# A change to a kernel

A Trainium2 kernel in raw Bass. Each change is traced through the code before it is run; then its result is given, and at the end why.

## The inputs

From the reference program:

~~~python
D_MODEL = 2048
BATCH = 1
SEQ = 256
DEPTH = 2
PLE_DIM = 256
RET_WIDTH = D_MODEL // 2
RET_HEADS = 4
RET_HEAD_DIM = RET_WIDTH // RET_HEADS
RET_CHUNK = 128
RET_ROT_BASE = 10000.0
ATT_HEAD_DIM = 64
ATT_WIDTH = D_MODEL - RET_WIDTH
ATT_HEADS = ATT_WIDTH // ATT_HEAD_DIM
ATT_KV_HEADS = ATT_HEADS // 8
KV_WIDTH = ATT_KV_HEADS * ATT_HEAD_DIM
WINDOW = 128
ROPE_THETA = 10000.0
MIX_WIDTH = RET_WIDTH + ATT_WIDTH
SPLIT_SIZES = [RET_WIDTH, RET_WIDTH, RET_WIDTH, RET_WIDTH, ATT_WIDTH, KV_WIDTH, KV_WIDTH]
IN_WIDTH = sum(SPLIT_SIZES)
SPLIT_POINTS = np.cumsum(SPLIT_SIZES)[:-1].tolist()
D_FF = 5632
CONV_WIDTH = 3
LN_EPS = 1e-5
GN_EPS = 1e-6
DEEPNORM_ALPHA = (2 * DEPTH) ** 0.25
DEEPNORM_BETA = (8 * DEPTH) ** -0.25
kernel_name = "hybrid_retention_swa_sink_deepnorm"
F32 = jnp.float32
~~~

The reference program's inputs, by name, type and shape:

~~~text
x: float32 [1, 256, 2048]
p: float32 [2, 1, 256, 256]
positions: int32 [1, 256]
w_in: float32 [2, 2048, 5376]
w_out: float32 [2, 2048, 2048]
ret_norm_g: float32 [2, 1024]
ret_norm_b: float32 [2, 1024]
attn_sinks: float32 [2, 16]
ln1_g: float32 [2, 2048]
ln1_b: float32 [2, 2048]
w_ffn_up: float32 [2, 2048, 11264]
ffn_conv_w: float32 [2, 3, 11264]
ffn_conv_b: float32 [2, 11264]
w_ffn_down: float32 [2, 5632, 2048]
ln2_g: float32 [2, 2048]
ln2_b: float32 [2, 2048]
w_ple_gate: float32 [2, 2048, 2048]
b_ple_gate: float32 [2, 2048]
w_ple_proj: float32 [2, 256, 2048]
~~~

## The kernel

This version passes the check below. Parts that the changes do not touch are left out, as marked.

~~~python
from contextlib import ExitStack, contextmanager
import numpy as np
import concourse.bass as bass
from concourse import mybir
F32 = mybir.dt.float32
F32R = mybir.dt.float32r
I32 = mybir.dt.int32
ALU = mybir.AluOpType
ACT = mybir.ActivationFunctionType
AX_X = mybir.AxisListType.X
P = 128
D_MODEL, SEQ, DEPTH, PLE_DIM = 2048, 256, 2, 256
D_FF = 5632
M = SEQ // P
KD = D_MODEL // P
RET_HEADS, RET_DIM = 4, 256
RET_WIDTH = RET_HEADS * RET_DIM
ATT_HEADS, ATT_KV, ATT_DIM = 16, 2, 64
ATT_WIDTH = ATT_HEADS * ATT_DIM
RQ, RK, RV, RG, AQ = (n * RET_WIDTH for n in range(5))
AK = AQ + ATT_WIDTH
AV = AK + ATT_KV * ATT_DIM
IN_WIDTH = AV + ATT_KV * ATT_DIM
FREQS = RET_DIM // 2 + ATT_DIM // 2
ALPHA = float((2 * DEPTH) ** 0.25)
LN_EPS, GN_EPS = 1e-5, 1e-6
MASKED = -3.0e38
PANEL = 2048
RAW_SLOTS, SPLIT_SLOTS = 4, 2
BANK = 512
FF_GROUP = 4
FF_GROUPS = D_FF // P // FF_GROUP
KFF = D_FF // P
KV_PANELS = 2
IN_LOOPS, IN_BODY = AK // 1024, 8
OUT_PANELS = KD
PLE_PANELS = PLE_DIM // P
UP_BODY = 8
GATE_PANELS = KD
KV_AT = 0
# ... lines 41 to 56 stand in the diff
    def __init__(self, eng, sem):
        self.eng, self.sem, self.base, self.n = eng, sem, 0, 0
    def __call__(self, instruction):
# ... lines 60 to 63 left out
    def loop(self, count, links):
        base, first = self.base, self.n
        with self.eng.Fori(0, count) as i:
            self.base = base + i * links
# ... lines 68 to 73 stand in the diff
def angle_parts(value, lowest_bits):
    parts = []
    for bit in lowest_bits:
# ... lines 77 to 84 left out
def build(nc, a, out):
    with ExitStack() as ctx:
        def sb(name, shape, dt=F32):
            return ctx.enter_context(nc.sbuf_tensor(name, shape, dt))
        def sem(name):
            return ctx.enter_context(nc.semaphore(name))
        xt = sb("xt", [P, M, D_MODEL])
        work = sb("work", [P, KFF * SEQ])
        xT_hi = sb("xT_hi", [P, KD, SEQ], F32R)
        xT_lo = sb("xT_lo", [P, KD, SEQ], F32R)
        pT_hi = sb("pT_hi", [P, PLE_PANELS, SEQ], F32R)
        pT_lo = sb("pT_lo", [P, PLE_PANELS, SEQ], F32R)
        raw = sb("raw", [P, RAW_SLOTS, PANEL])
        w_hi = sb("w_hi", [P, SPLIT_SLOTS, PANEL], F32R)
        w_lo = sb("w_lo", [P, SPLIT_SLOTS, PANEL], F32R)
        vec = sb("vec", [P, 2, D_MODEL])
# ... lines 101 to 111 left out
        proj = work[:, 0:M * IN_WIDTH].rearrange("p (m c) -> p m c", m=M)
# ... lines 113 to 117 left out
        p_tok = scratch[:, 0:M * PLE_DIM].rearrange("p (m c) -> p m c", m=M)
# ... lines 119 to 130 left out
        ple = scratch[:, 0:4096].rearrange("p (m c) -> p m c", m=M)
        tmp = [scratch[:, 4096:5120], scratch[:, 5120:6144]]
        conv_rows = scratch[:, 4096:4608].rearrange("p (k c) -> p k c", k=4)
        conv = scratch[:, 6144:6144 + 4 * 2 * KFF].rearrange("p (k c) -> p k c", k=4)
        stats = small[:, 0:48].rearrange("p (m s) -> p m s", m=M)
        moments = small[:, 48:52].rearrange("p (m s) -> p m s", m=M)
        rstd = small[:, 52:54]
# ... lines 138 to 144 left out
        conv_group = small[:, 0:32].rearrange("p (k h c) -> p k h c", k=4, h=2)
        ps = ctx.enter_context(nc.psum_tensor("ps", [P, 8, BANK], F32))
# ... lines 147 to 149 left out
        panels_used = sem("panels_used")
# ... lines 151 to 156 left out
        ln_vec_loaded = sem("ln_vec_loaded")
        ple_vec_loaded = sem("ple_vec_loaded")
# ... lines 159 to 162 left out
        x_normed = sem("x_normed")
        transposed = sem("transposed")
        xT_hi_done = sem("xT_hi_done")
        xT_lo_done = sem("xT_lo_done")
        proj_copied = sem("proj_copied")
# ... lines 168 to 191 left out
        sums_taken = sem("sums_taken")
        ln_var = sem("ln_var")
        ln_std = sem("ln_std")
        ple_copied = sem("ple_copied")
        conv_transposed = sem("conv_transposed")
        conv_copied = sem("conv_copied")
        conv_begun = sem("conv_begun")
        conv_group_set = sem("conv_group_set")
# ... lines 200 to 206 stand in the diff
        g_hi = sem("g_hi")
        g_split = sem("g_split")
        waits_met = sem("waits_met")
        act_step = sem("act_step")
        dve_step = sem("dve_step")
        def stand_alone(eng):
            eng.sem_inc(waits_met, 1)
        block = ctx.enter_context(nc.Block())
        @block.sync
        def _(sp):
            def load(l, at, i, step, src, shape):
                s = at % RAW_SLOTS
                k, w = shape
                sp.wait_ge(panels_split, layered(l, PANELS, at + 1) + i * step)
                sp.dma_start(raw[:, s, :].rearrange("p (k w) -> p k w", k=k),
                             src.rearrange("(k p) w -> p k w", p=P)).then_inc(raw_arrived[s], 16)
            sp.dma_start(xt[:, :, :], a["x"][0].rearrange("(m p) c -> p m c", p=P)).then_inc(x_loaded, 16)
            with sp.Fori(0, DEPTH) as l:
                for n in range(KV_PANELS):
                    load(l, KV_AT + n, 0, 0, a["w_in"][l, n * 1024:(n + 1) * 1024, AK:IN_WIDTH], (8, 256))
                with sp.Fori(0, IN_LOOPS) as i:
                    for j in range(IN_BODY):
                        load(l, IN_AT + j, i, IN_BODY,
                             a["w_in"][l, (j % 4) * 512:(j % 4 + 1) * 512, bass.ds(i * 1024 + (j // 4) * 512, 512)],
                             (4, 512))
                for n in range(OUT_PANELS):
# ... lines 233 to 249 stand in the diff
        def _(pool):
            for dst, src in ((ident, "c_ident"), (band, "c_band"), (causal, "c_causal")):
                pool.dma_start(dst[:, :], a[src]).then_inc(consts_loaded, 16)
# ... lines 253 to 255 left out
                               a["positions"][0, m * P:(m + 1) * P].rearrange("(p o) -> p o", o=1)).then_inc(freq_loaded, 16)
            pool.dma_start(freq, a["c_freq"].to_broadcast([P, FREQS])).then_inc(freq_loaded, 16)
            def everywhere(dst, row, signal):
# ... lines 259 to 265 stand in the diff
                everywhere(vec[:, 0, 0:RET_WIDTH], a["ret_norm_g"][bass.ds(l, 1), :], ret_vec_loaded)
                everywhere(vec[:, 0, RET_WIDTH:], a["ret_norm_b"][bass.ds(l, 1), :], ret_vec_loaded)
                everywhere(vec[:, 1, :], a["ln1_g"][bass.ds(l, 1), :], ln_vec_loaded)
# ... lines 269 to 283 stand in the diff
        @block.scalar
        def _(act):
            link = Chain(act, act_step)
            def split(l, at, i=0, step=0):
                act.wait_ge(raw_arrived[at % RAW_SLOTS],
                            (layered(l, PANELS // RAW_SLOTS, at // RAW_SLOTS + 1) + i * (step // RAW_SLOTS)) * 16)
                act.wait_ge(panels_used, layered(l, PANELS, at + 1) + i * step)
                nc.scalar.copy(w_hi[:, at % SPLIT_SLOTS, :], raw[:, at % RAW_SLOTS, :]).then_inc(hi_split, 1)
            def used(l, n):
                return layered(l, PANELS, n + SPLIT_SLOTS)
            def take_transposed(l, first):
                for b in range(XT_BANKS):
                    act.wait_ge(transposed, layered(l, T_BANKS, first + b + 1))
                    nc.scalar.copy(xT_hi[:, 2 * b:2 * b + 2, :].rearrange("p k t -> p (k t)"),
                                   ps[:, b, :]).then_inc(xT_hi_done, 1)
            def norm_root(l, first):
                for m in range(M):
                    act.wait_ge(ln_var, layered(l, 2 * M, first + m + 1))
                    nc.scalar.activation(rstd[:, m:m + 1], rstd[:, m:m + 1], ACT.Sqrt).then_inc(ln_std, 1)
            act.sem_inc(proj_copied, 1)
            act.wait_ge(angles_reduced, 2)
            nc.scalar.activation(sine[:, :, :], angle, ACT.Sin)
            nc.scalar.activation(cosine[:, :, :], fine_k, ACT.Sin).then_inc(tables_made, 1)
# ... lines 307 to 319 stand in the diff
                            split(l, IN_AT + j + 1, i, IN_BODY)
# ... lines 321 to 327 stand in the diff
                    act.wait_ge(qk_transposed, layered(l, QK_BANKS, n + 1))
                    nc.scalar.copy(dst[n].rearrange("p c t -> p (c t)"), ps[:, n % 8, :]).then_inc(qk_copied, 1)
                def exponentials(n):
                    u, keys = n % 2, P * (1 + n // 4)
                    act.wait_ge(max_done, layered(l, UNITS, n + 1))
# ... lines 333 to 336 left out
                def take_probsT(n):
                    u, kc = n % 2, 1 + n // 4
                    act.wait_ge(probsT_done, layered(l, UNITS, n + 1))
                    for b in range(2):
                        nc.scalar.copy(
                            probsT[u][:, 2 * b:2 * b + 2, 0:kc * P],
                            ps[:, 4 + b, :].rearrange("p (h k) -> p h k", h=2)[:, :, 0:kc * P]).then_inc(probsT_copied, 1)
                def take_attention(n):
                    m, quad = n // 4, n % 4
                    act.wait_ge(att_done, layered(l, UNITS, n + 1))
# ... lines 347 to 355 left out
                for h in range(RET_HEADS):
                    act.wait_ge(ret_scores_done, layered(l, RET_HEADS, h + 1))
                    nc.scalar.copy(scoresT[h % 2][:, 256:384], ps[:, h % 2, 256:384]).then_inc(ret_cross_copied, 1)
                    act.wait_ge(ret_done, layered(l, RET_HEADS, h + 1))
                    nc.scalar.copy(ret_y[:, :, h * 256:(h + 1) * 256],
                                   ps[:, 2 + h % 2, :].rearrange("p (m c) -> p m c", m=M)).then_inc(ret_copied, 1)
                nc.scalar.activation(ret_sig, proj[:, :, RG:AQ], ACT.Sigmoid).then_inc(ret_sigmoid, 1)
                act.wait_ge(ret_var, layered(l, 1, 1))
                nc.scalar.activation(ret_rstd, ret_rstd, ACT.Sqrt).then_inc(ret_std, 1)
                for b in range(4):
                    act.wait_ge(ret_transposed, layered(l, 4, b + 1))
                    nc.scalar.copy(xT_hi[:, 2 * b:2 * b + 2, :].rearrange("p k t -> p (k t)"),
# ... lines 368 to 415 stand in the diff
            link = Chain(dve, dve_step)
            tt, ts, stt = nc.vector.tensor_tensor, nc.vector.tensor_scalar, nc.vector.scalar_tensor_tensor
            def used(l, n):
                return layered(l, PANELS, n + SPLIT_SLOTS)
            def split(l, at, i=0, step=0):
                dve.wait_ge(hi_split, layered(l, PANELS, at + 1) + i * step)
                tt(w_lo[:, at % SPLIT_SLOTS, :], raw[:, at % RAW_SLOTS, :],
                   w_hi[:, at % SPLIT_SLOTS, :].bitcast(F32), ALU.subtract).then_inc(panels_split, 1)
            def take_transposed(l, first):
                for b in range(XT_BANKS):
                    dve.wait_ge(xT_hi_done, layered(l, T_BANKS, first + b + 1))
# ... lines 427 to 452 stand in the diff
                cos = cosine[:, m, table:table + half].unsqueeze(1).to_broadcast([P, n, half])
                sin = sine[:, m, table:table + half].unsqueeze(1).to_broadcast([P, n, half])
                x1_sin = rot_a[:, 0:n * half].rearrange("p (h f) -> p h f", h=n)
# ... lines 456 to 459 left out
                link(tt(x2, x2, cos, ALU.mult))
                tt(x1, x1, x2_sin, ALU.subtract)
                link(tt(x2, x2, x1_sin, ALU.add))
# ... lines 463 to 469 stand in the diff
                last = ts(angle[:, m, :], freq, position_f[:, m:m + 1], None, ALU.mult)
            link(last)
            def turns(dst, src, turn):
# ... lines 473 to 485 left out
            link(ts(angle, angle, pi, -pi, ALU.min, ALU.max))
            link(stt(fine_k, angle, -1.0, angle, ALU.mult, ALU.max))
            ts(fine_k, fine_k, -1.0, float(np.pi / 2), ALU.mult, ALU.add).then_inc(angles_reduced, 2)
# ... lines 489 to 495 stand in the diff
                    split(l, KV_AT + n + 1)
                stand_alone(dve)
                with dve.Fori(0, IN_LOOPS) as i:
# ... lines 499 to 502 left out
                dve.wait_ge(proj_copied, layered(l, COPIES, COPIES + 1))
# ... lines 504 to 540 left out
                def take_attention(n):
                    m, quad = n // 4, n % 4
                    dve.wait_ge(att_hi, layered(l, UNITS, n + 1))
                    part = (slice(None), slice(8 + 2 * quad, 10 + 2 * quad), slice(m * P, (m + 1) * P))
# ... lines 545 to 566 left out
                ts(ret_rstd, ret_moments[:, :, :, 1], GN_EPS, None, ALU.add).then_inc(ret_var, 1)
# ... lines 568 to 579 left out
                tt(ret_y, ret_y, ret_sig, ALU.mult).then_inc(ret_gated, 1)
                for b in range(4):
                    dve.wait_ge(ret_hi, layered(l, 4, b + 1))
                    tt(xT_lo[:, 2 * b:2 * b + 2, :].rearrange("p k t -> p (k t)"), ps[:, 4 + b, :],
                       xT_hi[:, 2 * b:2 * b + 2, :].rearrange("p k t -> p (k t)").bitcast(F32),
# ... lines 585 to 699 stand in the diff
                        for j in range(4):
# ... lines 701 to 707 stand in the diff
                           [[k_twice[:, m, kv, :, :].rearrange("p e d -> p (e d)") for m in range(M)]
                            for kv in range(ATT_KV)],
                           [[proj[:, m, c * P:(c + 1) * P] for m in range(M)] for c in range(16)]]
# ... lines 711 to 721 left out
                def scores(n):
                    m, quad, u, keys = n // 4, n % 4, n % 2, P * (1 + n // 4)
                    if n >= 2:
                        pe.wait_ge(max_done, layered(l, UNITS, n - 1))
                    for c in range(2):
                        for e in range(2):
                            half = slice(64 * e, 64 * e + 64)
# ... lines 729 to 772 left out
                for h in range(RET_HEADS):
                    pe.wait_ge(ret_scores_masked, layered(l, RET_HEADS, h + 1))
                    if h >= 2:
                        pe.wait_ge(ret_copied, layered(l, RET_HEADS, h - 1))
                    s, cols = scoresT[h % 2], slice(RV + h * RET_DIM, RV + (h + 1) * RET_DIM)
# ... lines 778 to 780 left out
                    mm(y[:, 1, :], s[:, P:2 * P], proj[:, 1, cols], start=False, stop=True).then_inc(ret_done, 1)
# ... lines 782 to 784 left out
                for b in range(4):
                    for c in (0, 1):
                        for m in range(M):
                            last = transpose(ps[:, 4 + b, c * SEQ + m * P:c * SEQ + (m + 1) * P],
                                             ret_y[:, m, (2 * b + c) * P:(2 * b + c + 1) * P])
# ... lines 790 to 816 stand in the diff
                            products = []
                            for k in range(4):
                                for c in range(FF_GROUP):
                                    w = slice(k * 512 + c * P, k * 512 + (c + 1) * P)
# ... lines 821 to 845 stand in the diff
    att = np.power(f(10000.0), -np.arange(0, ATT_DIM, 2, dtype=f) / f(ATT_DIM))
    i = np.arange(P)
# ... lines 848 to 872 left out
~~~

## The check

Each version is built for the chip and then run in the instruction-level simulator with its race detector on. The run must end, and the outputs must be finite and agree with the reference within bounds. A version can fail by a data race, a semaphore race, a deadlock, NaN or inf, wrong values, a read of memory that it has not written, or a refusal by the build. The simulator fills memory that was never written with NaN and refuses most reads of bytes that still belong to an earlier tile. The race detector takes semaphore waits and drains, with what follows from them, as order. Queue order serves between TensorE's matmuls and transposes, except in the row-tile case below; on another engine it does not order a compute instruction's write after an earlier compute instruction's read, whatever the distance. It also counts as data races, when nothing orders them, two engines on one PSUM bank and 32-partition quadrant, reads included; two matmuls from different row tiles of one tiling mode into one bank and quadrant; and two Pool instructions in which different Q7 cores both read or both write the same 16 partitions, the cores being counted from each operand's start partition. A wait on an engine's compute instruction covers its earlier compute instructions. Most reads of SBUF or PSUM bytes last written under another tensor's name are refused, padding included.

## Change 1, to the kernel above

~~~diff
--- before.py
+++ after.py
@@ -41,16 +41,17 @@
 IN_AT = KV_AT + KV_PANELS
 OUT_AT = IN_AT + IN_LOOPS * IN_BODY
 PLE_AT = OUT_AT + OUT_PANELS
-UP_AT = PLE_AT + PLE_PANELS
-GATE_AT = UP_AT + FF_GROUPS * UP_BODY
-DOWN_AT = GATE_AT + GATE_PANELS
+GATE_AT = PLE_AT + PLE_PANELS
+UP_AT = GATE_AT + GATE_PANELS
+DOWN_AT = UP_AT + FF_GROUPS * UP_BODY
 PANELS = DOWN_AT + KFF
 COPIES = 2 * (1 + 2 * IN_LOOPS)
 XT_BANKS = KD // 2
 T_BANKS = 2 * XT_BANKS + 1
 QK_BANKS = 4 + 1 + 4 + 4
 UNITS = M * ATT_KV * 2
-EVACS = 3 * 8 + 0
+TAPS = 2 * FF_GROUPS
+NORMS = 4
 def layered(l, per_layer, n):
     return l * per_layer + n
 class Chain:
@@ -68,6 +69,7 @@
             yield i
             assert self.n - first == links, (self.n - first, links)
         self.base, self.n = base, first + count * links
+PLE_BANKS = (1, 2, 3, 4, 5, 6, 7, 0)
 SCALE = 160
 TWO_PI = 6283185307179586476925286766559005768394338798750 * 2 ** SCALE // 10 ** 48
 PERIODS = 4096
@@ -200,7 +202,6 @@
         gate_conv = sem("gate_conv")
         gate_sigmoid = sem("gate_sigmoid")
         up_taken = sem("up_taken")
-        gated_done = sem("gated_done")
         ple_sums = sem("ple_sums")
         ple_sigmoid = sem("ple_sigmoid")
         ple_used = sem("ple_used")
@@ -233,17 +234,17 @@
                     load(l, OUT_AT + n, 0, 0, a["w_out"][l, n * P:(n + 1) * P, :], (1, D_MODEL))
                 for n in range(PLE_PANELS):
                     load(l, PLE_AT + n, 0, 0, a["w_ple_proj"][l, n * P:(n + 1) * P, :], (1, D_MODEL))
+                for n in range(GATE_PANELS):
+                    load(l, GATE_AT + n, 0, 0, a["w_ple_gate"][l, n * P:(n + 1) * P, :], (1, D_MODEL))
                 with sp.Fori(0, FF_GROUPS) as i:
                     for j in range(UP_BODY):
                         load(l, UP_AT + j, i, UP_BODY,
                              a["w_ffn_up"][l, (j % 4) * 512:(j % 4 + 1) * 512,
                                            bass.ds(i * 512 + (j // 4) * D_FF, 512)], (4, 512))
-                for n in range(GATE_PANELS):
-                    load(l, GATE_AT + n, 0, 0, a["w_ple_gate"][l, n * P:(n + 1) * P, :], (1, D_MODEL))
                 with sp.Fori(0, KFF // 4) as i:
                     for j in range(4):
                         load(l, DOWN_AT + j, i, 4, a["w_ffn_down"][l, bass.ds(i * 512 + j * P, P), :], (1, D_MODEL))
-            sp.wait_ge(x_normed, 2 * M * DEPTH + M)
+            sp.wait_ge(x_normed, 2 * NORMS * DEPTH + NORMS)
             sp.dma_start(out[0].rearrange("(m p) c -> p m c", p=P), xt[:, :, :]).then_inc(stored, 16)
             sp.wait_ge(stored, 16)
         @block.gpsimd
@@ -259,7 +260,7 @@
                 pool.dma_start(dst, row.to_broadcast([P, row.shape[1]])).then_inc(signal, 16)
             pool.wait_ge(tables_made, 1)
             with pool.Fori(0, DEPTH) as l:
-                pool.wait_ge(x_normed, layered(l, 2 * M, M))
+                pool.wait_ge(x_normed, layered(l, 2 * NORMS, NORMS))
                 stand_alone(pool)
                 pool.dma_start(p_tok, a["p"][l, 0].rearrange("(m p) c -> p m c", p=P)).then_inc(p_loaded, 16)
                 everywhere(sinks[:, :], a["attn_sinks"][bass.ds(l, 1), :], sinks_loaded)
@@ -269,15 +270,15 @@
                 pool.wait_ge(ret_gated, layered(l, 1, 1))
                 stand_alone(pool)
                 everywhere(vec[:, 0, :], a["ln1_b"][bass.ds(l, 1), :], ln_vec_loaded)
-                pool.wait_ge(x_normed, layered(l, 2 * M, 2 * M))
-                stand_alone(pool)
-                everywhere(vec[:, 0, :], a["b_ple_gate"][bass.ds(l, 1), :], ple_vec_loaded)
-                everywhere(vec[:, 1, :], a["ln2_g"][bass.ds(l, 1), :], ln_vec_loaded)
                 for k in range(3):
                     pool.dma_start(conv_rows[0:2 * KFF, k, :],
                                    a["ffn_conv_w"][l, k].rearrange("(c f) -> c f", f=P)).then_inc(conv_loaded, 16)
                 pool.dma_start(conv_rows[0:2 * KFF, 3, :],
                                a["ffn_conv_b"][l].rearrange("(c f) -> c f", f=P)).then_inc(conv_loaded, 16)
+                pool.wait_ge(x_normed, layered(l, 2 * NORMS, 2 * NORMS))
+                stand_alone(pool)
+                everywhere(vec[:, 0, :], a["b_ple_gate"][bass.ds(l, 1), :], ple_vec_loaded)
+                everywhere(vec[:, 1, :], a["ln2_g"][bass.ds(l, 1), :], ln_vec_loaded)
                 pool.wait_ge(ple_sums, layered(l, 4, 4))
                 stand_alone(pool)
                 everywhere(vec[:, 0, :], a["ln2_b"][bass.ds(l, 1), :], ln_vec_loaded)
@@ -307,13 +308,13 @@
             with link.loop(DEPTH, 0) as l:
                 take_transposed(l, 0)
                 act.wait_ge(transposed, layered(l, T_BANKS, XT_BANKS + 1))
-                nc.scalar.copy(pT_hi[:, :, :].rearrange("p k t -> p (k t)"), ps[:, 0, :]).then_inc(xT_hi_done, 1)
+                nc.scalar.copy(pT_hi[:, :, :].rearrange("p k t -> p (k t)"), ps[:, 2, :]).then_inc(xT_hi_done, 1)
                 split(l, 0)
                 for n in range(KV_PANELS):
                     split(l, KV_AT + n + 1)
                 act.wait_ge(panels_used, used(l, IN_AT))
                 for m in range(M):
-                    nc.scalar.copy(proj[:, m, AK:IN_WIDTH], ps[:, 4 + m, 0:256]).then_inc(proj_copied, 1)
+                    nc.scalar.copy(proj[:, m, AK:IN_WIDTH], ps[:, m, 0:256]).then_inc(proj_copied, 1)
                 with act.Fori(0, IN_LOOPS) as i:
                     for half in range(2):
                         for j in range(4 * half, 4 * half + 4):
@@ -321,7 +322,7 @@
                         act.wait_ge(panels_used, used(l, IN_AT + 4 * half + 4) + i * IN_BODY)
                         for m in range(M):
                             nc.scalar.copy(proj[:, m, bass.ds(i * 1024 + half * 512, 512)],
-                                           ps[:, 2 * half + m, :]).then_inc(proj_copied, 1)
+                                           ps[:, 2 - 2 * half + m, :]).then_inc(proj_copied, 1)
                 dst = [aqT[:, 2 * n:2 * n + 2] for n in range(4)] + [akT] \
                     + [rqT[:, 2 * n:2 * n + 2] for n in range(4)] + [rkT[:, 2 * n:2 * n + 2] for n in range(4)]
                 for n in range(QK_BANKS):
@@ -368,48 +369,63 @@
                                    ps[:, 4 + b, :]).then_inc(ret_hi, 1)
                 for n in range(OUT_PANELS):
                     split(l, OUT_AT + n + 1)
+                act.wait_ge(conv_transposed, layered(l, 1, 1))
+                nc.scalar.copy(conv, ps[:, 0, 0:4 * 2 * KFF].rearrange("p (k c) -> p k c", k=4)).then_inc(conv_copied, 1)
+                split(l, PLE_AT + 1)
                 norm_root(l, 0)
-                for n in range(PLE_PANELS):
-                    split(l, PLE_AT + n + 1)
-                act.wait_ge(panels_used, used(l, UP_AT))
-                for b in range(8):
+                split(l, PLE_AT + 2)
+                act.wait_ge(panels_used, used(l, GATE_AT))
+                for b in PLE_BANKS:
                     nc.scalar.copy(ple[:, b // 4, (b % 4) * BANK:(b % 4 + 1) * BANK], ps[:, b, :]).then_inc(ple_copied, 1)
                 take_transposed(l, XT_BANKS + 1)
-                act.wait_ge(conv_transposed, layered(l, 1, 1))
-                nc.scalar.copy(conv, ps[:, 4, 0:4 * 2 * KFF].rearrange("p (k c) -> p k c", k=4)).then_inc(conv_copied, 1)
-                stand_alone(act)
-                with act.Fori(0, FF_GROUPS) as i:
-                    for half in range(2):
-                        for j in range(4 * half, 4 * half + 4):
-                            split(l, UP_AT + j + 1, i, UP_BODY)
+                for n in range(GATE_PANELS):
+                    split(l, GATE_AT + n + 1)
+                def begin_conv(half, p, i):
+                    if p < 2:
                         act.wait_ge(panels_used, used(l, UP_AT + 4 * half + 4) + i * UP_BODY)
-                        if half == 0:
-                            act.wait_ge(conv_group_set, layered(l, FF_GROUPS, 1) + i)
-                        for c in range(FF_GROUP):
+                        act.wait_ge(conv_group_set, layered(l, TAPS, half + 1) + i * 2)
+                        for c in (2 * p, 2 * p + 1):
                             if half == 0:
                                 dst = work[:, bass.ds(i * (FF_GROUP * SEQ) + c * SEQ, SEQ)]
                             else:
                                 dst = tmp[1][:, c * SEQ:(c + 1) * SEQ]
                             last = nc.scalar.activation(
-                                dst, ps[:, 2 * half + c // 2, (c % 2) * SEQ:(c % 2 + 1) * SEQ], ACT.Identity,
+                                dst, ps[:, 2 * half + p, (c % 2) * SEQ:(c % 2 + 1) * SEQ], ACT.Identity,
                                 bias=conv_group[:, 3, half, c:c + 1], scale=conv_group[:, 2, half, c:c + 1])
-                            if c % 2:
-                                last.then_inc(conv_begun, 1)
-                        if half == 0:
-                            act.wait_ge(gate_conv, layered(l, FF_GROUPS, 2) + i)
-                            stand_alone(act)
-                            nc.scalar.activation(tmp[0], work[:, bass.ds(i * (FF_GROUP * SEQ), FF_GROUP * SEQ)],
-                                                 ACT.Sigmoid).then_inc(gate_sigmoid, 1)
-                for n in range(GATE_PANELS - 1):
-                    split(l, GATE_AT + n + 1)
+                        last.then_inc(conv_begun, 1)
+                    elif p == 2 and half == 0:
+                        act.wait_ge(gate_conv, layered(l, FF_GROUPS, 2) + i)
+                        stand_alone(act)
+                        nc.scalar.activation(tmp[0], work[:, bass.ds(i * (FF_GROUP * SEQ), FF_GROUP * SEQ)],
+                                             ACT.Sigmoid).then_inc(gate_sigmoid, 1)
                 for n in range(4):
+                    split(l, UP_AT + n + 1)
                     act.wait_ge(ple_sums, layered(l, 4, n + 1))
                     nc.scalar.activation(tmp[n % 2], tmp[n % 2], ACT.Sigmoid).then_inc(ple_sigmoid, 1)
-                with act.Fori(0, KFF // 4) as i:
+                with act.Fori(0, FF_GROUPS - 1) as i:
+                    for j in range(UP_BODY):
+                        split(l, UP_AT + 4 + j + 1, i, UP_BODY)
+                        begin_conv(j // 4, j % 4, i)
+                def down_step(j, i):
+                    split(l, DOWN_AT + j, i, 4)
+                    act.wait_ge(panels_used, used(l, DOWN_AT + j - 3) + i * 4)
+                    nc.scalar.copy(xT_hi[:, j % 4, :], work[:, bass.ds(i * (4 * SEQ) + j * SEQ, SEQ)]).then_inc(g_hi, 1)
+                for j in range(4):
+                    if j < 3:
+                        split(l, DOWN_AT - 4 + j + 1)
+                    else:
+                        down_step(0, 0)
+                    begin_conv(0, j, FF_GROUPS - 1)
+                for j in range(4):
+                    down_step(j + 1, 0)
+                    if j == 0:
+                        begin_conv(1, 0, FF_GROUPS - 1)
+                        begin_conv(1, 1, FF_GROUPS - 1)
+                with act.Fori(1, KFF // 4 - 1) as i:
                     for j in range(4):
-                        split(l, DOWN_AT + j, i, 4)
-                        act.wait_ge(panels_used, used(l, DOWN_AT + j - 3) + i * 4)
-                        nc.scalar.copy(xT_hi[:, j, :], work[:, bass.ds(i * (4 * SEQ) + j * SEQ, SEQ)]).then_inc(g_hi, 1)
+                        down_step(j + 1, i)
+                for j in range(3):
+                    down_step(j + 1, KFF // 4 - 1)
                 norm_root(l, M)
         @block.vector
         def _(dve):
@@ -427,26 +443,29 @@
                     tt(xT_lo[:, 2 * b:2 * b + 2, :].rearrange("p k t -> p (k t)"), ps[:, b, :],
                        xT_hi[:, 2 * b:2 * b + 2, :].rearrange("p k t -> p (k t)").bitcast(F32),
                        ALU.subtract).then_inc(xT_lo_done, 1)
-            def add_and_norm(l, products, factor, first):
+            def add_and_norm(l, products, factor, norm, between=lambda: None):
                 dve.wait_ge(panels_used, used(l, products))
+                for b in range(8):
+                    part = xt[:, b // 4, (b % 4) * BANK:(b % 4 + 1) * BANK]
+                    stt(part, part, factor, ps[:, b, :], ALU.mult, ALU.add).then_inc(sums_taken, 1)
+                between()
                 for m in range(M):
-                    for n in range(4):
-                        part = xt[:, m, n * BANK:(n + 1) * BANK]
-                        stt(part, part, factor, ps[:, 4 * m + n, :], ALU.mult, ALU.add).then_inc(sums_taken, 1)
-                    dve.wait_ge(sums_taken, layered(l, 16, 8 * first // M + 4 * m + 4))
+                    dve.wait_ge(sums_taken, layered(l, 16, 8 * norm + 4 * m + 4))
                     for n in range(4):
                         last = nc.vector.bn_stats(stats[:, m, 6 * n:6 * n + 6], xt[:, m, n * BANK:(n + 1) * BANK])
                     link(last)
                     stand_alone(dve)
                     link(nc.vector.bn_aggr(moments[:, m, :], stats[:, m, :]))
                     ts(rstd[:, m:m + 1], moments[:, m, 1:2], LN_EPS, None, ALU.add).then_inc(ln_var, 1)
-                dve.wait_ge(ln_vec_loaded, layered(l, 64, 32 * (1 + first // M)))
                 for m in range(M):
-                    dve.wait_ge(ln_std, layered(l, 2 * M, first + m + 1))
+                    dve.wait_ge(ln_std, layered(l, 2 * M, norm * M + m + 1))
                     link(nc.vector.reciprocal(rstd[:, m:m + 1], rstd[:, m:m + 1]))
-                    link(stt(xt[:, m, :], xt[:, m, :], moments[:, m, 0:1], vec[:, 1, :], ALU.subtract, ALU.mult))
-                    stt(xt[:, m, :], xt[:, m, :], rstd[:, m:m + 1], vec[:, 0, :],
-                        ALU.mult, ALU.add).then_inc(x_normed, 1)
+                dve.wait_ge(ln_vec_loaded, layered(l, 64, 32 * (1 + norm)))
+                for part in range(NORMS):
+                    m, cols = part % M, slice(part // M * 1024, part // M * 1024 + 1024)
+                    x = xt[:, m, cols]
+                    link(stt(x, x, moments[:, m, 0:1], vec[:, 1, cols], ALU.subtract, ALU.mult))
+                    stt(x, x, rstd[:, m:m + 1], vec[:, 0, cols], ALU.mult, ALU.add).then_inc(x_normed, 1)
             def rotate(heads, table, m):
                 n, half = heads.shape[1], heads.shape[3]
                 x1, x2 = heads[:, :, 0, :], heads[:, :, 1, :]
@@ -463,7 +482,7 @@
             dve.sem_inc(panels_split, RAW_SLOTS)
             dve.sem_inc(gate_conv, 1)
             dve.sem_inc(up_taken, 1)
-            dve.sem_inc(x_normed, M)
+            dve.sem_inc(x_normed, NORMS)
             dve.wait_ge(freq_loaded, 16 * (M + 1))
             link(nc.vector.tensor_copy(position_f[:, :], position[:, :]))
             for m in range(M):
@@ -489,7 +508,7 @@
             with link.loop(DEPTH, LINKS) as l:
                 take_transposed(l, 0)
                 dve.wait_ge(xT_hi_done, layered(l, T_BANKS, XT_BANKS + 1))
-                tt(pT_lo[:, :, :].rearrange("p k t -> p (k t)"), ps[:, 0, :],
+                tt(pT_lo[:, :, :].rearrange("p k t -> p (k t)"), ps[:, 2, :],
                    pT_hi[:, :, :].rearrange("p k t -> p (k t)").bitcast(F32), ALU.subtract).then_inc(xT_lo_done, 1)
                 split(l, 0)
                 for n in range(KV_PANELS):
@@ -585,115 +604,143 @@
                        ALU.subtract).then_inc(ret_lo, 1)
                 for n in range(OUT_PANELS):
                     split(l, OUT_AT + n + 1)
-                add_and_norm(l, PLE_AT, ALPHA, 0)
-                for n in range(PLE_PANELS):
-                    split(l, PLE_AT + n + 1)
+                add_and_norm(l, PLE_AT, ALPHA, 0, lambda: split(l, PLE_AT + 1))
+                split(l, PLE_AT + 2)
                 take_transposed(l, XT_BANKS + 1)
+                for n in range(GATE_PANELS):
+                    split(l, GATE_AT + n + 1)
+                def set_taps(half, i):
+                    link(nc.vector.tensor_copy(conv_group[:, :, half, :],
+                                               conv[:, :, bass.ds(i * FF_GROUP + half * KFF, FF_GROUP)]))
+                    dve.sem_inc(conv_group_set, 1)
+                def convolve(half, p, i):
+                    group = work[:, bass.ds(i * (FF_GROUP * SEQ), FF_GROUP * SEQ)]
+                    if p < 2:
+                        dve.wait_ge(conv_begun, layered(l, 4 * FF_GROUPS, 2 * half + p + 1) + i * 4)
+                        for back in (1, 2):
+                            for c in (2 * p, 2 * p + 1):
+                                u = ps[:, 2 * half + p, (c % 2) * SEQ:(c % 2 + 1) * SEQ - back]
+                                if half == 0:
+                                    dst = work[:, bass.ds(i * (FF_GROUP * SEQ) + c * SEQ + back, SEQ - back)]
+                                else:
+                                    dst = tmp[1][:, c * SEQ + back:(c + 1) * SEQ]
+                                last = stt(dst, u, conv_group[:, 2 - back, half, c:c + 1], dst, ALU.mult, ALU.add)
+                            link(last)
+                        if p == 1:
+                            dve.sem_inc((gate_conv, up_taken)[half], 1)
+                    elif p == 2:
+                        if half == 0:
+                            dve.wait_ge(gate_sigmoid, layered(l, FF_GROUPS, 1) + i)
+                        link(tt(group, group, tmp[half], ALU.mult))
+                    else:
+                        set_taps(1 - half, i + half)
                 dve.wait_ge(conv_copied, layered(l, 1, 1))
-                stand_alone(dve)
-                with link.loop(FF_GROUPS, UP_LINKS) as i:
-                    for half in range(2):
-                        link(nc.vector.tensor_copy(conv_group[:, :, half, :],
-                                                   conv[:, :, bass.ds(i * FF_GROUP + half * KFF, FF_GROUP)]))
-                    dve.sem_inc(conv_group_set, 1)
-                    for half in range(2):
-                        for j in range(4 * half, 4 * half + 4):
-                            split(l, UP_AT + j + 1, i, UP_BODY)
-                        for b in range(2):
-                            dve.wait_ge(conv_begun, layered(l, 4 * FF_GROUPS, 2 * half + b + 1) + i * 4)
-                            for back in (1, 2):
-                                for c in (2 * b, 2 * b + 1):
-                                    u = ps[:, 2 * half + b, (c % 2) * SEQ:(c % 2 + 1) * SEQ - back]
-                                    if half == 0:
-                                        dst = work[:, bass.ds(i * (FF_GROUP * SEQ) + c * SEQ + back, SEQ - back)]
-                                    else:
-                                        dst = tmp[1][:, c * SEQ + back:(c + 1) * SEQ]
-                                    last = stt(dst, u, conv_group[:, 2 - back, half, c:c + 1], dst, ALU.mult, ALU.add)
-                                link(last)
-                        group = work[:, bass.ds(i * (FF_GROUP * SEQ), FF_GROUP * SEQ)]
-                        if half == 0:
-                            dve.sem_inc(gate_conv, 1)
-                            dve.wait_ge(gate_sigmoid, layered(l, FF_GROUPS, 1) + i)
-                            link(tt(group, group, tmp[0], ALU.mult))
-                        else:
-                            dve.sem_inc(up_taken, 1)
-                            link(tt(group, group, tmp[1], ALU.mult))
-                dve.sem_inc(gated_done, 1)
-                for n in range(GATE_PANELS - 1):
-                    split(l, GATE_AT + n + 1)
+                set_taps(0, 0)
                 dve.wait_ge(ple_vec_loaded, layered(l, 16, 16))
-                dve.wait_ge(panels_used, used(l, DOWN_AT))
+                def finish_ple(n):
+                    m, cols = n // 2, slice((n % 2) * 1024, (n % 2 + 1) * 1024)
+                    dve.wait_ge(ple_sigmoid, layered(l, 4, n + 1))
+                    link(tt(ple[:, m, cols], ple[:, m, cols], tmp[n % 2], ALU.mult))
+                    link(stt(xt[:, m, cols], xt[:, m, cols], ALPHA, ple[:, m, cols], ALU.mult, ALU.add))
                 for n in range(4):
+                    split(l, UP_AT + n + 1)
                     m, cols = n // 2, slice((n % 2) * 1024, (n % 2 + 1) * 1024)
+                    if n == 0:
+                        dve.wait_ge(panels_used, used(l, UP_AT))
+                    if n >= 2:
+                        finish_ple(n - 2)
                     tt(tmp[n % 2].rearrange("p (b c) -> p b c", b=2), ps[:, 2 * n:2 * n + 2, :],
                        vec[:, 0, cols].rearrange("p (b c) -> p b c", b=2), ALU.add).then_inc(ple_sums, 1)
-                    if n % 2:
-                        for k in (n - 1, n):
-                            c = slice((k % 2) * 1024, (k % 2 + 1) * 1024)
-                            dve.wait_ge(ple_sigmoid, layered(l, 4, k + 1))
-                            link(tt(ple[:, m, c], ple[:, m, c], tmp[k % 2], ALU.mult))
-                            link(stt(xt[:, m, c], xt[:, m, c], ALPHA, ple[:, m, c], ALU.mult, ALU.add))
+                finish_ple(2)
+                finish_ple(3)
                 stand_alone(dve)
-                with dve.Fori(0, KFF // 4) as i:
+                with link.loop(FF_GROUPS - 1, UP_LINKS) as i:
+                    for j in range(UP_BODY):
+                        split(l, UP_AT + 4 + j + 1, i, UP_BODY)
+                        convolve(j // 4, j % 4, i)
+                def down_step(j, i):
+                    split(l, DOWN_AT + j, i, 4)
+                    dve.wait_ge(g_hi, layered(l, KFF, j + 1) + i * 4)
+                    tt(xT_lo[:, j % 4, :], work[:, bass.ds(i * (4 * SEQ) + j * SEQ, SEQ)],
+                       xT_hi[:, j % 4, :].bitcast(F32), ALU.subtract).then_inc(g_split, 1)
+                for j in range(4):
+                    if j < 3:
+                        split(l, DOWN_AT - 4 + j + 1)
+                    else:
+                        down_step(0, 0)
+                    convolve(0, j, FF_GROUPS - 1)
+                for j in range(4):
+                    down_step(j + 1, 0)
+                    if j == 0:
+                        convolve(1, 0, FF_GROUPS - 1)
+                        convolve(1, 1, FF_GROUPS - 1)
+                    if j == 1:
+                        convolve(1, 2, FF_GROUPS - 1)
+                stand_alone(dve)
+                with dve.Fori(1, KFF // 4 - 1) as i:
                     for j in range(4):
-                        split(l, DOWN_AT + j, i, 4)
-                        dve.wait_ge(g_hi, layered(l, KFF, j + 1) + i * 4)
-                        tt(xT_lo[:, j, :], work[:, bass.ds(i * (4 * SEQ) + j * SEQ, SEQ)],
-                           xT_hi[:, j, :].bitcast(F32), ALU.subtract).then_inc(g_split, 1)
-                add_and_norm(l, PANELS, 1.0, M)
+                        down_step(j + 1, i)
+                for j in range(3):
+                    down_step(j + 1, KFF // 4 - 1)
+                add_and_norm(l, PANELS, 1.0, 1)
         @block.tensor
         def _(pe):
             mm = nc.tensor.matmul
             def panel(l, at, i, step, products):
                 pe.wait_ge(panels_split, layered(l, PANELS, at + 1 + RAW_SLOTS) + i * step)
-                for bank, hi, lo, x_hi, x_lo, first, last, flip in products:
+                for bank, hi, lo, x_hi, x_lo, first, last, flip, wait in products:
+                    if wait:
+                        pe.wait_ge(*wait)
                     pairs = ((x_hi, lo), (x_hi, hi), (x_lo, hi))
                     for n, (x, w) in enumerate(pairs):
                         lhs, rhs = (w, x) if flip else (x, w)
                         done = mm(bank, lhs, rhs, start=first and n == 0, stop=last and n == 2,
                                   skip_group_check=flip)
                 done.then_inc(panels_used, 1)
-            def tokens_by_columns(s, k_chunks, width, x_slots, banks, first, last, xh=xT_hi, xl=xT_lo):
+            def tokens_by_columns(s, k_chunks, width, x_slots, banks, first, last, xh=xT_hi, xl=xT_lo,
+                                  order=None, waits={}):
+                order = order or [(m, n) for m in range(M) for n in range((width + BANK - 1) // BANK)]
                 found = []
                 for k in range(k_chunks):
-                    for m in range(M):
-                        for n in range((width + BANK - 1) // BANK):
-                            lo, hi = k * width + n * BANK, k * width + min(width, (n + 1) * BANK)
-                            x = (slice(None), x_slots[k], slice(m * P, (m + 1) * P))
-                            found.append((banks(m, n)[:, 0:hi - lo], w_hi[:, s, lo:hi], w_lo[:, s, lo:hi], xh[x], xl[x],
-                                          first and k == 0, last and k == k_chunks - 1, False))
+                    for m, n in order:
+                        lo, hi = k * width + n * BANK, k * width + min(width, (n + 1) * BANK)
+                        x = (slice(None), x_slots[k], slice(m * P, (m + 1) * P))
+                        found.append((banks(m, n)[:, 0:hi - lo], w_hi[:, s, lo:hi], w_lo[:, s, lo:hi], xh[x], xl[x],
+                                      first and k == 0, last and k == k_chunks - 1, False, waits.get((m, n))))
                 return found
             def transpose(dst, src):
                 return nc.tensor.transpose(dst, src, ident[:, :])
-            def transpose_x(l, first):
+            def transpose_x(l, norm):
                 for b in range(XT_BANKS):
+                    if b % 4 == 0:
+                        pe.wait_ge(x_normed, layered(l, 2 * NORMS, NORMS * norm + (b // 4 + 1) * M))
+                    if norm == 1:
+                        pe.wait_ge(ple_copied, layered(l, 8, PLE_BANKS.index(b) + 1))
                     for k in (2 * b, 2 * b + 1):
                         for m in range(M):
                             col = (k % 2) * SEQ + m * P
                             last = transpose(ps[:, b, col:col + P], xt[:, m, k * P:(k + 1) * P])
                     last.then_inc(transposed, 1)
-            def wide(l, at, n, k, banks8=lambda m, n: ps[:, 4 * m + n, :], last=False, i=0, step=0, first=False,
-                     slot=None, xh=xT_hi, xl=xT_lo):
-                panel(l, at + n, i, step,
-                      tokens_by_columns((at + n) % SPLIT_SLOTS, 1, D_MODEL, [k if slot is None else slot], banks8,
-                                        first, last, xh, xl))
+            def wide(l, at, slot, first, last, i=0, step=0, xh=xT_hi, xl=xT_lo, order=None, waits={}):
+                panel(l, at, i, step,
+                      tokens_by_columns(at % SPLIT_SLOTS, 1, D_MODEL, [slot], lambda m, n: ps[:, 4 * m + n, :],
+                                        first, last, xh, xl, order, waits))
             pe.sem_inc(panels_used, SPLIT_SLOTS)
             pe.wait_ge(x_loaded, 16)
             pe.wait_ge(consts_loaded, 64)
             with pe.Fori(0, DEPTH) as l:
-                pe.wait_ge(x_normed, layered(l, 2 * M, M))
                 transpose_x(l, 0)
                 pe.wait_ge(p_loaded, layered(l, 16, 16))
-                pe.wait_ge(xT_lo_done, layered(l, T_BANKS, 1))
+                pe.wait_ge(xT_lo_done, layered(l, T_BANKS, 3))
                 for k in range(PLE_PANELS):
                     for m in range(M):
-                        last = transpose(ps[:, 0, k * SEQ + m * P:k * SEQ + (m + 1) * P], p_tok[:, m, k * P:(k + 1) * P])
+                        last = transpose(ps[:, 2, k * SEQ + m * P:k * SEQ + (m + 1) * P], p_tok[:, m, k * P:(k + 1) * P])
                 last.then_inc(transposed, 1)
-                pe.wait_ge(xT_lo_done, layered(l, T_BANKS, XT_BANKS + 1))
                 for n in range(KV_PANELS):
+                    pe.wait_ge(xT_lo_done, layered(l, T_BANKS, 4 if n == 0 else XT_BANKS + 1))
                     panel(l, KV_AT + n, 0, 0,
                           tokens_by_columns((KV_AT + n) % SPLIT_SLOTS, 8, 256, range(8 * n, 8 * n + 8),
-                                            lambda m, n: ps[:, 4 + m, :], n == 0, n == 1))
+                                            lambda m, n: ps[:, m, :], n == 0, n == 1))
                 with pe.Fori(0, IN_LOOPS) as i:
                     for half in range(2):
                         pe.wait_ge(proj_copied, layered(l, COPIES, 2 * half + 1) + i * 4)
@@ -701,7 +748,7 @@
                             at = IN_AT + 4 * half + j
                             panel(l, at, i, IN_BODY,
                                   tokens_by_columns(at % SPLIT_SLOTS, 4, 512, range(4 * j, 4 * j + 4),
-                                                    lambda m, n: ps[:, 2 * half + m, :], j == 0, j == 3))
+                                                    lambda m, n: ps[:, 2 - 2 * half + m, :], j == 0, j == 3))
                 pe.wait_ge(rotated, layered(l, 1, 1))
                 pe.wait_ge(proj_copied, layered(l, COPIES, COPIES + 1))
                 sources = [[[proj[:, m, AQ + c * P:AQ + (c + 1) * P] for m in range(M)] for c in range(8)],
@@ -790,27 +837,27 @@
                     last.then_inc(ret_transposed, 1)
                 pe.wait_ge(ret_lo, layered(l, 4, 4))
                 for n in range(OUT_PANELS):
-                    wide(l, OUT_AT, n, n, first=n == 0, last=n == OUT_PANELS - 1)
-                pe.wait_ge(sums_taken, layered(l, 16, 8))
-                for n in range(PLE_PANELS):
-                    wide(l, PLE_AT, n, n, first=n == 0, last=n == PLE_PANELS - 1, xh=pT_hi, xl=pT_lo)
-                pe.wait_ge(x_normed, layered(l, 2 * M, 2 * M))
-                pe.wait_ge(ple_copied, layered(l, 8, 8))
-                transpose_x(l, XT_BANKS + 1)
+                    wide(l, OUT_AT + n, n, n == 0, n == OUT_PANELS - 1)
                 pe.wait_ge(conv_loaded, layered(l, 64, 64))
-                pe.wait_ge(xT_lo_done, layered(l, T_BANKS, T_BANKS - 3))
+                pe.wait_ge(sums_taken, layered(l, 16, 1))
                 for k in range(4):
-                    last = nc.tensor.transpose(ps[:, 4, k * 2 * KFF:(k + 1) * 2 * KFF], conv_rows[0:2 * KFF, k, :],
+                    last = nc.tensor.transpose(ps[:, 0, k * 2 * KFF:(k + 1) * 2 * KFF], conv_rows[0:2 * KFF, k, :],
                                                ident[0:2 * KFF, 0:2 * KFF])
                 last.then_inc(conv_transposed, 1)
+                order = [(b // 4, b % 4) for b in PLE_BANKS]
+                waits = {(b // 4, b % 4): (sums_taken, layered(l, 16, b + 1)) for b in PLE_BANKS if b}
+                waits[0, 0] = (conv_copied, layered(l, 1, 1))
+                for n in range(PLE_PANELS):
+                    wide(l, PLE_AT + n, n, n == 0, n == PLE_PANELS - 1, xh=pT_hi, xl=pT_lo, order=order,
+                         waits=waits if n == 0 else {})
+                transpose_x(l, 1)
                 pe.wait_ge(xT_lo_done, layered(l, T_BANKS, T_BANKS))
-                stand_alone(pe)
+                for n in range(GATE_PANELS):
+                    wide(l, GATE_AT + n, n, n == 0, n == GATE_PANELS - 1)
                 with pe.Fori(0, FF_GROUPS) as i:
                     for half in range(2):
-                        if half == 0:
-                            pe.wait_ge(gate_conv, layered(l, FF_GROUPS, 1) + i)
-                        else:
-                            pe.wait_ge(up_taken, layered(l, FF_GROUPS, 1) + i)
+                        pe.wait_ge(ple_sums, layered(l, 4, half + 1))
+                        pe.wait_ge((gate_conv, up_taken)[half], layered(l, FF_GROUPS, 1) + i)
                         for j in range(4):
                             at = UP_AT + 4 * half + j
                             s = at % SPLIT_SLOTS
@@ -821,25 +868,25 @@
                                     products.append((ps[:, 2 * half + c // 2, (c % 2) * SEQ:(c % 2 + 1) * SEQ],
                                                      w_hi[:, s, w], w_lo[:, s, w],
                                                      xT_hi[:, 4 * j + k, :], xT_lo[:, 4 * j + k, :],
-                                                     j == 0 and k == 0 and c % 2 == 0, j == 3 and k == 3, True))
+                                                     j == 0 and k == 0 and c % 2 == 0, j == 3 and k == 3, True, None))
                             panel(l, at, i, UP_BODY, products)
-                pe.wait_ge(gate_conv, layered(l, FF_GROUPS, FF_GROUPS + 1))
-                pe.wait_ge(up_taken, layered(l, FF_GROUPS, FF_GROUPS + 1))
-                for n in range(GATE_PANELS):
-                    wide(l, GATE_AT, n, n, first=n == 0, last=n == GATE_PANELS - 1)
                 pe.wait_ge(ple_sums, layered(l, 4, 4))
-                def down(j, i, first, last):
-                    pe.wait_ge(g_split, layered(l, KFF, j % 4 + 1) + i * 4)
-                    wide(l, DOWN_AT, j % 4, j % 4, i=i, step=4, first=first, last=last)
-                for j in range(4):
-                    down(j, 0, j == 0, False)
+                order = [(1, n) for n in range(4)] + [(0, n) for n in range(4)]
+                waits = {(0, 0): (gate_conv, layered(l, FF_GROUPS, FF_GROUPS + 1)),
+                         (0, 2): (up_taken, layered(l, FF_GROUPS, FF_GROUPS + 1))}
+                def down(j, i, first=False, last=False, waits={}):
+                    pe.wait_ge(g_split, layered(l, KFF, j + 1) + i * 4)
+                    wide(l, DOWN_AT + j, j, first, last, i=i, step=4, order=order, waits=waits)
+                down(0, 0, first=True, waits=waits)
+                for j in range(1, 4):
+                    down(j, 0)
                 with pe.Fori(1, KFF // 4 - 1) as i:
                     for j in range(4):
-                        down(j, i, False, False)
+                        down(j, i)
                 for j in range(4):
-                    down(j, KFF // 4 - 1, False, j == 3)
-UP_LINKS = 2 + 2 * 4 + 2
-LINKS = (3 + 1) * 2 + (3 + 1) * 2 + UNITS * 3 + UNITS * 2 + 2 * RET_HEADS * M + 5 + 2 * (2 * M + 2 * M) + FF_GROUPS * UP_LINKS + 8
+                    down(j, KFF // 4 - 1, last=j == 3)
+UP_LINKS = 2 * (2 * 2 + 1 + 1)
+LINKS = 2 * M * 4 + UNITS * 5 + 2 * RET_HEADS * M + 5 + 2 * (3 * M + NORMS) + 1 + 8 + FF_GROUPS * UP_LINKS - 1
 def constants():
     f = np.float32
     ret = f(1.0) / np.power(f(10000.0), np.linspace(0.0, 1.0, RET_DIM // 2, dtype=f))
~~~

### Trace

1. The diff, hunk by hunk.
 - Panels reordered: PLE, GATE, UP, DOWN. `TAPS = 22` and `NORMS = 4` are new, as is `PLE_BANKS`.
 - `gated_done` dropped. SP loads GATE before UP and waits `x_normed` at 20.
 - Pool: `x_normed` counts change, and the `conv_rows` loads move ahead of the norm wait.
 - ACT: p copy from bank 2, KV from banks 0 and 1, input projection from banks 2,3 then 0,1. The conv copy comes from bank 0 before PLE, the UP loop is skewed, and `down_step` is one panel ahead.
 - DVE: sums first, `between`, four norm parts, `set_taps`, `convolve`, `finish_ple`.
 - PE: waits inside panels, bank orders, finer `x_normed` and `ple_copied` waits. `UP_LINKS` and `LINKS` change.

2. Panel numbers. KV 0, IN 2, OUT 42, PLE 58, GATE 60, UP 76, DOWN 164, PANELS 208. 208 divides by 4, so the `raw_arrived` count of 52 per layer holds. ACT and DVE split 0, 1..2, 3..42 and 43..58. Then PLE+1 and PLE+2 give 59 and 60, GATE gives 61..76, the PLE tail gives 77..80, ten UP trips give 81..160, then 161..163 and 164. `down_step(1..4, 0)` gives 165..168, `Fori(1, 10)` gives 169..204, and the tail gives 205..207. Each panel is split once, in order.

3. `x_normed`. It starts at 4 and gains 8 per layer. PE's first norm wait in layer 1 is 8+2=10, which follows parts 0 and 1: m=0 and m=1, columns 0..1023. Transposes b=0..3 read exactly those columns; b=4..7 wait 12. For norm 1 in layer 0 the waits are 6 and 8. Pool waits 4, 12 and 8, 16; SP waits 4+16=20. DVE meanwhile writes only columns from 1024 on.

4. KV and projection banks. The p transpose writes bank 2 after `xT_lo_done` 3, so both readers of bank 2 are done. KV panel 0 reads chunks 0..7, filled by b=0..3, and waits 4; it writes banks 0,1. Panel 1 waits 9. In the IN loop half 0 uses banks 2,3 at `proj_copied` 1, their readers being covered by the wait for 9. Half 1 uses banks 0,1 at 3, after both KV copies. Trip 1 waits 5 and 7, the copies of the same banks. The last, trip 4, waits 17 and 19.

5. Does the early `conv_rows` load hit live scratch? It occupies columns 4096:4608 and now waits only for `ret_gated`. `tmp[0]` shares those columns, but its last readers belong to the previous layer. The placement of `ret_y`, which PE still reads after `ret_gated`, is in lines left out; no fault can be drawn from that. On the other side, `conv_rows` is read before the PLE panels, and DVE overwrites `tmp[0]` only after `dve.wait_ge(panels_used, used(l, UP_AT))`.

6. Bank 0 between OUT and PLE. DVE reads banks 0..7 with `sums_taken` 1..8. PE's conv transposes wait `layered(l, 16, 1)`, then ACT copies bank 0. PLE's first panel takes bank b at `sums_taken` b+1 and bank 0 last, at `conv_copied`. Is there a cycle? ACT needs `conv_transposed`, which needs Pool's loads (before Pool's norm wait) and one sum. DVE's `between` split needs hi_split of 59, which ACT makes after the conv copy. ACT's `norm_root` precedes split 60, which needs PLE panel 58 used. Every wait points to earlier work.

7. PLE copies and second transposes. ACT copies banks 1..7 then 0 after both PLE panels. PE waits `PLE_BANKS.index(b) + 1`, so bank 0 waits 8. GATE's matmuls wait `xT_lo_done` 17, after the last DVE read of any bank.

8. PLE tail and UP start. DVE's n-th sum reads banks 2n, 2n+1. UP half 0 (banks 0,1) waits sum 1, half 1 (banks 2,3) sum 2. Split 77 needs panel 75 used, not an UP panel; split 78 needs panel 76, which needs only sum 1. `finish_ple(n - 2)` links its read of `tmp` before the sum rewrites it, and Pool's `ln2_b` load waits for sum 4.

9. Skewed UP loop. Trip 0, j=0: split 81 needs panel 79 used, which is the last of half 0, and `begin_conv(0, 0)` waits the same. `conv_group_set` is 1 from `set_taps(0, 0)`, 2 from `convolve(0, 3)`, 3 from `convolve(1, 3)`; ACT waits 1+2i and 2+2i. At j=5 split 86 needs panel 84, whose `gate_conv` 2 came at j=1. At j=7 split 88 needs 86. Trip 5 repeats with 8 added per trip; trip 9 ends at 160. The total of taps is 22.

10. Are the shared buffers safe there? ACT's `begin_conv(1, ...)` rewrites `tmp[1]` after `conv_group_set` 2+2i, which DVE raises after the previous linked product or `finish_ple(3)`. ACT's sigmoid rewrites `tmp[0]` after `gate_conv` of its group, later than the previous group's linked product. `conv_group` overlaps `stats`, but `bn_aggr` is linked before `set_taps`, and norm 1's `bn_stats` follows `conv_begun` 44. PSUM: DVE reads a bank after ACT's increment for both halves of it, and PE returns only after `gate_conv` or `up_taken`, raised after a link.

11. Into DOWN. `down_step(0, 0)` overwrites xT slot 0 after `used(l, DOWN_AT - 3)`, meaning panels up to 160 are used. Panel 160 is the last group's half 1, j=0, the last reader of slots 0..3. Later steps wait for panel j-4 of the same slot. Group 0 of `work` is final, since ACT has met `conv_group_set` 3. Chunk 40, in the last group, is read at loop trip 9; ACT's `panels_used` there depends on DVE splits issued after the linked `convolve(1, 2, 10)`.

12. Does PE stick at DOWN panel 164? It writes banks 4..7 first after sum 4, bank 0 at `gate_conv` 12, bank 2 at `up_taken` 12. ACT issues split 165 (needs 163 used) and both half-1 convolutions before split 166 (needs 164 used). DVE does `down_step(1, 0)` and then convolves, raising 12. No cycle forms.

13. Link counts. One UP trip has 2+2+1+1 links per half, 12 in all. The last group lacks one `set_taps`, the -1; the first `set_taps` is the +1. Each norm has 2M+M+4=10, matching `3 * M + NORMS`; PLE has 8. `ln_vec_loaded` still rises 64 per layer in the order g1, b1, g2, b2.

14. Operand legality. The new DVE and ACT forms read one PSUM operand at most and write SBUF; per the Trainium skill on PSUM, two engines must not meet on one bank, and steps 4, 6 to 10 and 12 found order on the changed banks.

15. Weighing. No fault follows from the printed lines. The riskiest new access is `conv_rows` landing early, beside `ret_y`, whose place is unseen. Next is the overwrite of xT slot 0 during the last UP group, closed by `act.wait_ge(panels_used, used(l, DOWN_AT + j - 3) + i * 4)`. The forecast is a pass.

Verdict before the run: it passes the check (chance of passing: 81 in 100).

### Result

The version passed the check.

## Why change 1 passed

A near version deadlocked:

~~~text
DeadlockException: Deadlock detected!
simulate(): machine quiescent with 20 timeline(s) still parked — deadlock:
  Core 0: DVE waits for ACT, ACT waits for PE, PE waits for DVE.
  The program has branches, so an instruction said to be still to come may never run.
  Core 0: DVE is stuck at I-2912 (TensorTensor, kernel.py:436): hi_split (Sem104) i
~~~

From that version to this one:

~~~diff
--- before.py
+++ after.py
@@ -419,5 +419,7 @@
                 for j in range(4):
                     down_step(j + 1, 0)
-                    begin_conv(1, j, FF_GROUPS - 1)
+                    if j == 0:
+                        begin_conv(1, 0, FF_GROUPS - 1)
+                        begin_conv(1, 1, FF_GROUPS - 1)
                 with act.Fori(1, KFF // 4 - 1) as i:
                     for j in range(4):
@@ -612,5 +614,5 @@
                                                conv[:, :, bass.ds(i * FF_GROUP + half * KFF, FF_GROUP)]))
                     dve.sem_inc(conv_group_set, 1)
-                def convolve(half, p, i, next_taps=True):
+                def convolve(half, p, i):
                     group = work[:, bass.ds(i * (FF_GROUP * SEQ), FF_GROUP * SEQ)]
                     if p < 2:
@@ -631,5 +633,5 @@
                             dve.wait_ge(gate_sigmoid, layered(l, FF_GROUPS, 1) + i)
                         link(tt(group, group, tmp[half], ALU.mult))
-                    elif next_taps:
+                    else:
                         set_taps(1 - half, i + half)
                 dve.wait_ge(conv_copied, layered(l, 1, 1))
@@ -670,5 +672,9 @@
                 for j in range(4):
                     down_step(j + 1, 0)
-                    convolve(1, j, FF_GROUPS - 1, next_taps=False)
+                    if j == 0:
+                        convolve(1, 0, FF_GROUPS - 1)
+                        convolve(1, 1, FF_GROUPS - 1)
+                    if j == 1:
+                        convolve(1, 2, FF_GROUPS - 1)
                 stand_alone(dve)
                 with dve.Fori(1, KFF // 4 - 1) as i:
~~~

The tightest place is the hand-over to DOWN. PE's first DOWN panel, 164, carries `(0, 2): (up_taken, layered(l, FF_GROUPS, FF_GROUPS + 1))`. DVE raises that 12th `up_taken` (counting from the initial 1) in `convolve(1, 1, FF_GROUPS - 1)`. ACT's split of panel 166 waits until 166 - 2 = 164 is used. So both half-1 convolutions must come before `down_step(2, 0)`, and the passing version issues them under `if j == 0:` on ACT and on DVE.

The near version called `begin_conv(1, j, ...)` and `convolve(1, j, ...)` after `down_step(j + 1, 0)`. At j=1 ACT's split 166 waited for panel 164, PE held 164 for `up_taken`, and DVE waited on `hi_split` for 166 before it could reach `convolve(1, 1)`. The message names this cycle: DVE waits for ACT, ACT for PE, PE for DVE, with DVE stuck at a TensorTensor waiting on `hi_split`, as `split` does. The message is cut off before the awaited value, so panel 166 comes from the code, not from the message.

The deciding rule comes from the code: the two split slots, each engine's program order, and the wait placed inside panel 164. Moving `convolve(1, 2)` to j=1 is not part of the cycle.

The trace in hindsight. The forecast was right. Step 12 decided it: split 165 needs 163 used, both half-1 convolutions follow, and only then comes split 166, which needs 164 used. That is the order the near version broke. Recounted: panels 0 to 207, 22 taps, 12 links per UP trip, 10 links per norm, `gate_conv` and `up_taken` 12. No step changes the verdict, but step 11 is loose: "panel j-4 of the same slot" holds only from `down_step(4, 0)` on. `down_step(1, 0)` to `down_step(3, 0)` wait for UP panels 161 to 163, which come after 160, the last reader of slots 0..3. Step 5 rested on left-out lines for the place of `ret_y`. The pass settles that doubt for the checker: the early `conv_rows` load raised no race there. What a chip does is not run.

To carry over. When work that frees a PSUM bank is interleaved with weight splits running ahead, find the first panel whose matmuls wait for that bank. Check that the freeing work precedes, on every engine, the split that needs that panel used.
